# A change to a kernel

A Trainium2 kernel in raw Bass. Each change is traced through the code before it is run; then its result is given, and at the end why.

## The inputs

From the reference program:

~~~python
D_MODEL = 1024
BATCH = 1
SEQ = 1024
DEPTH = 1
CHUNK = 64
N_Q_HEADS = 8
N_KV_HEADS = 2
GQA_GROUP = N_Q_HEADS // N_KV_HEADS
HEAD_DIM = 64
ATT_WIDTH = N_Q_HEADS * HEAD_DIM
ATT_KV_WIDTH = N_KV_HEADS * HEAD_DIM
WINDOW = 128
BAND_CHUNKS = WINDOW // CHUNK
ROPE_THETA = 10000.0
DN_HEADS = 4
DN_HEAD_DIM = 128
DN_WIDTH = DN_HEADS * DN_HEAD_DIM
DN_QKV = 3 * DN_WIDTH
CONV_K = 4
D_FF = 4 * D_MODEL
N_BRANCHES = 2
IN_SPLITS = (ATT_WIDTH, ATT_KV_WIDTH, ATT_KV_WIDTH, DN_QKV, DN_HEADS, DN_HEADS, DN_WIDTH, N_BRANCHES * D_MODEL)
IN_COLS = int(sum(IN_SPLITS))
SPLIT_POINTS = tuple(int(v) for v in np.cumsum(IN_SPLITS)[:-1])
DEEPNORM_ALPHA = (2 * DEPTH) ** 0.25
DEEPNORM_BETA = (8 * DEPTH) ** -0.25
LN_EPS = 1e-5
RMS_EPS = 1e-6
kernel_name = "hybrid_swa_sink_gated_deltanet_deepnorm"
_drawn_inputs = setup_inputs
def setup_inputs(seed: int = 0) -> dict:
    key = jax.random.key(seed)
    ks = jax.random.split(key, 16)
    L = DEPTH
    nrm = jax.random.normal
    x = nrm(ks[0], (BATCH, SEQ, D_MODEL), jnp.float32)
    w_in = nrm(ks[1], (L, D_MODEL, IN_COLS), jnp.float32) * D_MODEL ** -0.5
    attn_sink = nrm(ks[2], (L, N_Q_HEADS), jnp.float32) * 0.5
    conv_w = nrm(ks[3], (L, CONV_K, DN_QKV), jnp.float32) * CONV_K ** -0.5
    a_log = jnp.log(jax.random.uniform(ks[4], (L, DN_HEADS), jnp.float32, minval=1.0, maxval=16.0))
    dt = jnp.exp(jax.random.uniform(ks[5], (L, DN_HEADS), jnp.float32, minval=math.log(1e-3), maxval=math.log(1e-1)))
    dt_bias = dt + jnp.log(-jnp.expm1(-dt))
    dn_norm_w = 1.0 + 0.1 * nrm(ks[6], (L, DN_HEAD_DIM), jnp.float32)
    w_branch_attn = nrm(ks[7], (L, ATT_WIDTH, D_MODEL), jnp.float32) * ATT_WIDTH ** -0.5
    w_branch_dn = nrm(ks[8], (L, DN_WIDTH, D_MODEL), jnp.float32) * DN_WIDTH ** -0.5
    w_out = nrm(ks[9], (L, D_MODEL, D_MODEL), jnp.float32) * (D_MODEL ** -0.5) * DEEPNORM_BETA
    ln1_g = 1.0 + 0.1 * nrm(ks[10], (L, D_MODEL), jnp.float32)
    ln1_b = 0.02 * nrm(ks[11], (L, D_MODEL), jnp.float32)
    w_up = nrm(ks[12], (L, D_MODEL, D_FF), jnp.float32) * D_MODEL ** -0.5
    w_down = nrm(ks[13], (L, D_FF, D_MODEL), jnp.float32) * (D_FF ** -0.5) * DEEPNORM_BETA
    ln2_g = 1.0 + 0.1 * nrm(ks[14], (L, D_MODEL), jnp.float32)
    ln2_b = 0.02 * nrm(ks[15], (L, D_MODEL), jnp.float32)
    return {'x': x, 'w_in': w_in, 'attn_sink': attn_sink, 'conv_w': conv_w, 'a_log': a_log, 'dt_bias': dt_bias, 'dn_norm_w': dn_norm_w, 'w_branch_attn': w_branch_attn, 'w_branch_dn': w_branch_dn, 'w_out': w_out, 'ln1_g': ln1_g, 'ln1_b': ln1_b, 'w_up': w_up, 'w_down': w_down, 'ln2_g': ln2_g, 'ln2_b': ln2_b}
def setup_inputs(seed=0):
    import zlib
    import numpy as np
    out = dict(_drawn_inputs(seed))
    spreads = {}
    factors = {'attn_sink': 8.0, 'a_log': 3.564, 'dn_norm_w': 3.307, 'ln1_b': 2.714, 'ln2_b': 2.878}
    for name, (base, spread) in spreads.items():
        noise = np.random.default_rng([zlib.crc32(name.encode()), seed]).standard_normal(out[name].shape)
        drawn = base * np.exp(spread * noise) if base else spread * noise
        out[name] = __import__('jax').numpy.asarray(drawn.astype(out[name].dtype))
    for name, factor in factors.items():
        out[name] = (out[name] * factor).astype(out[name].dtype)
    return out
~~~

## The kernel

This version passes the check below. Parts that the changes do not touch are left out, as marked.

~~~python
from contextlib import ExitStack
import numpy as np
import concourse.bass as bass
from concourse import mybir
F32 = mybir.dt.float32
F32R = mybir.dt.float32r
I32 = mybir.dt.int32
ALU = mybir.AluOpType
ACT = mybir.ActivationFunctionType
AX = mybir.AxisListType.X
P = 128
D = 1024
S = 1024
KT = D // P
NT = S // P
HALF = S // 2
CH = 64
HD = 64
NH = 4
FF = 4 * D
# ... lines 21 to 27 left out
B_OUT = B_BR + KT
B_FFN = B_OUT + KT
# ... lines 30 to 39 stand in the diff
LN_EPS, RMS_EPS = 1e-5, 1e-6
QSCALE = float(P) ** -0.5
# ... lines 42 to 44 left out
G_RAW, G_CUM, G_BETA, G_NBEG, G_EG, G_EGL, G_SDE, G_SDO, G_MASK = 0, 4, 8, 12, 16, 20, 24, 28, 32
NV = 36
C_ID, C_UB, C_MU, C_ML, C_LV, C_ONE = 0, 1, 2, 3, 4, 10
NC = 11
# ... lines 49 to 56 stand in the diff
    c = np.zeros((P, NC, P), np.float32)
    c[:, C_ID] = np.eye(P)
# ... lines 59 to 75 left out
def hybrid_block(nc, A, out):
    with ExitStack() as ctx:
        base = 16512
        def at(name, kb, shape, dt=F32, extra=0):
            return nc.alloc_sbuf_tensor_at(name, shape, dt, offset=base + kb * KB + extra)
        def sem(name):
            return ctx.enter_context(nc.semaphore(name))
        park = nc.dram_tensor("park", [N_PARK, P, PAD + S], F32, kind="Internal").ap()
        vpark = nc.dram_tensor("vpark", [PAD + S, P], F32, kind="Internal").ap()
        xpark = nc.dram_tensor("xpark", [NT, P, D], F32, kind="Internal").ap()
        hpark = nc.dram_tensor("hpark", [NP, P, 7, HALF], F32, kind="Internal").ap()
# ... lines 87 to 141 left out
        mm_ = worka("mm", 512, [P, NH, P])
# ... lines 143 to 147 left out
        gta = [at(f"gta{q}", 80, [P, S], extra=8192 * q) for q in range(2)]
        gtb = [at(f"gtb{q}", 84, [P, S], extra=8192 * q) for q in range(2)]
        mg = at("mg", 0, [P, NT, 2, KT, P], F32R)
        acc = at("acc", 0, [P, NT, 2, D])
        hq = [at(f"hq{e}", 16 * e, [P, 8, HALF]) for e in range(2)]
# ... lines 153 to 172 stand in the diff
        sll = [at(f"sll{s}", SLOT_KB[s] + 4, [P, KT, P], F32R) for s in range(8)]
        raw = [at(f"raw{s}", 192 + 4 * s, [P, KT * P]) for s in range(2)]
        cst = at("cst", 200, [P, NC, P])
        G = at("G", 200, [P, NT, NV], extra=5632)
        o = [5632 + 4 * NT * NV]
        def small(name, shape, dt=F32):
            r = at(name, 200, shape, dt, extra=o[0])
# ... lines 180 to 201 left out
        bst = at("bst", 200, [P, NT, 2, 6], extra=4608)
        bmv = at("bmv", 200, [P, NT, 2], extra=4992)
        lva, lrs, lnt, nmr = [at(name, 200, [P, NT], extra=5056 + 32 * i) for i, name in enumerate(("lva", "lrs", "lnt", "nmr"))]
        ps = [ctx.enter_context(nc.psum_tensor(f"ps{i}", [P, 512], F32)) for i in range(8)]
# ... lines 206 to 213 left out
        w_raw_in = [sem(f"w_raw_in{i}") for i in range(2)]
        w_hi = sem("w_hi")
        w_ready = sem("w_ready")
        uni_mm = sem("uni_mm")
        uni_out = sem("uni_out")
        x_in = [sem(f"x_in{i}") for i in range(NT)]
# ... lines 220 to 307 left out
        out_used = sem("out_used")
        oz_mm = sem("oz_mm")
        z_ok = sem("z_ok")
        gb_in = sem("gb_in")
        x1_ok = sem("x1_ok")
# ... lines 313 to 334 stand in the diff
        ln2_ok = sem("ln2_ok")
        st_ok = sem("st_ok")
        nrm_ok = sem("nrm_ok")
        g_ok = sem("g_ok")
        gb2_in = sem("gb2_in")
# ... lines 340 to 345 stand in the diff
            def load_w(n, slot):
                if not (isinstance(n, int) and n < 2):
                    sp.wait_ge(w_ready, n - 1)
                src = A["wblk"][n, :, :] if isinstance(n, int) else A["wblk"][bass.ds(n, 1), :, :].rearrange("a p c -> p (a c)")
                sp.dma_start(raw[slot][:, :], src).then_inc(w_raw_in[slot], 16)
# ... lines 351 to 357 left out
            def load_qk(t):
# ... lines 359 to 369 left out
                sp.dma_start(cs[:, :, :], A["rope"][:, :, bass.ds(t * P, 192)]).then_inc(bt_in, 16)
# ... lines 371 to 429 left out
            for c in range(KT):
# ... lines 431 to 435 left out
                load_w(B_BR + 4 + c, c % 2 ^ B_BR % 2)
            for n in range(B_OUT + 4, B_FFN):
                load_w(n, n % 2)
            sp.wait_ge(uni_mm, 2 * B_OUT)
            for t in range(NT):
                if t == NT - 1:
# ... lines 442 to 505 stand in the diff
                sp.dma_start(out[t * P:(t + 1) * P, :], zt[t][:, :]).then_inc(res_out, 16)
            t = NT - 1
            for n in range(2):
                sp.wait_ge(ln2_ok, 2 * t + n + 1)
                sp.dma_start(out[t * P:(t + 1) * P, n * 512:(n + 1) * 512], zt[t][:, n * 512:(n + 1) * 512]).then_inc(res_out, 16)
# ... lines 511 to 517 left out
        def _(pool):
            def split(m, rawslot, hi, lo, n=None):
                n = 2 * m + rawslot if n is None else n
                pool.wait_ge(w_raw_in[rawslot], 16 * m + 16)
                pool.sem_inc(waited, 1)
# ... lines 523 to 529 stand in the diff
                pool.wait_ge(uni_mm, 4 * m + (2 * s - 2))
                split(m, s, ring2h[s], ring2l[s])
            def rope(t):
# ... lines 533 to 544 left out
                for e, r in enumerate((slice(0, CH), slice(CH, P))):
                    if e == 1:
                        pool.wait_ge(rope_low, t + 1)
                    for c in range(2):
                        ins = pool.tensor_tensor(qb[r, c, :, r], qraw[r, :, c * CH:(c + 1) * CH], qsw[r, :, c * CH:(c + 1) * CH], ALU.add)
                    ins.then_inc(rope_low if e == 0 else rope_ok, 1)
# ... lines 551 to 586 left out
        def _(act):
            cp = lambda o_, i_: act.activation(o_, i_, ACT.Copy)
# ... lines 589 to 711 left out
            def b_osq(t):
                act.wait_ge(o_mm, 2 * t + 2)
                for r, bank in ((slice(CH, P), O0h), (slice(0, CH), C0h)):
                    for h in range(NH):
                        ins = act.activation(osb[r, h, :], bank[r, h, :], ACT.Square, accum_out=ssb[r, h:h + 1])
# ... lines 717 to 763 left out
            for h in range(2):
                for k in range(2 * NH):
# ... lines 766 to 771 left out
                    cp(yh[:, k, sl], y[:, k, sl]).then_inc(ysp_h, 1)
            for c in range(KT):
# ... lines 774 to 777 left out
                for h in range(2):
                    act.wait_ge(mg_a, 2 * c + h + 1)
                    cp(mg[:, 4 * h:4 * h + 4, 0, c, :], gta[q][:, h * HALF:(h + 1) * HALF].rearrange("p (t s) -> p t s", t=4)).then_inc(mg_h, 1)
            def norm(t):
                act.wait_ge(st_ok, t + 1)
                act.activation(acc[:, t, 1, :], acc[:, t, 0, :], ACT.Identity, bias=nmr[:, t:t + 1], scale=lrs[:, t:t + 1]).then_inc(nrm_ok, 1)
            def x1_hi(t):
                for n in range(2):
# ... lines 786 to 793 stand in the diff
            norm(5)
            x1_hi(0)
            x1_hi(1)
            x1_hi(2)
            up_split(0)
# ... lines 799 to 806 stand in the diff
                u = 4 * q + j
                act.wait_ge(up_mm, u + 1)
# ... lines 809 to 842 stand in the diff
            def chain(ins):
                ins.then_inc(chain_step, 1)
                done["n"] += 1
                dve.wait_ge(chain_step, done["base"] + done["n"])
            tt = dve.tensor_tensor
            def newton(v, y_, t_):
                chain(dve.tensor_scalar(t_.bitcast(I32), v.bitcast(I32), 1, None, ALU.logical_shift_right))
                chain(dve.tensor_scalar(y_.bitcast(I32), t_.bitcast(I32), -1.0, MAGIC, ALU.mult, ALU.add))
                chain(tt(t_, y_, y_, ALU.mult))
                chain(tt(t_, t_, v, ALU.mult))
                chain(dve.scalar_tensor_tensor(out=t_, in0=t_, scalar=-10.0 / 3.0, in1=t_, op0=ALU.add, op1=ALU.mult))
                chain(dve.scalar_tensor_tensor(out=y_, in0=t_, scalar=5.0, in1=y_, op0=ALU.add, op1=ALU.mult))
# ... lines 855 to 860 left out
            for t in range(NT):
                dve.wait_ge(xh_ok, t + 1)
                sl = slice(t * P, (t + 1) * P)
                tt(xl[:, :, sl], xraw[:, :, sl], xh[:, :, sl].bitcast(F32), ALU.subtract).then_inc(xl_ok, 1)
# ... lines 865 to 870 left out
            def conv(b, p, first):
# ... lines 872 to 876 left out
                for k in range(1, 4):
                    ins = dve.scalar_tensor_tensor(out=cacc[p][:, :], in0=cb[p][:, k:k + S], scalar=w(k), in1=cacc[p][:, :], op0=ALU.mult, op1=ALU.add)
# ... lines 879 to 943 left out
            def a_m(t, p):
                dve.wait_ge(e_ok, t + 1)
                dve.wait_ge(kk_mm, t + 1)
                for h in range(NH):
                    ins = dve.scalar_tensor_tensor(out=mm_[:, h, :], in0=A0h[:, h, :], scalar=gs[p][:, G_BETA + h:G_BETA + h + 1],
# ... lines 949 to 988 left out
            def b_state(t, c, p):
                dve.wait_ge(ds_mm, 2 * t + (c + 1))
                g = G_SDE if c == 0 else G_SDO
                for h in range(NH):
                    ins = dve.scalar_tensor_tensor(out=st[:, h, :], in0=st[:, h, :], scalar=gs[p][:, g + h:g + h + 1],
# ... lines 994 to 1001 left out
            def b_yd(t):
                dve.wait_ge(ont_mm, t + 1)
                dve.wait_ge(bs_in, 16 * t + 16)
                for c in range(2):
                    ins = dve.scalar_tensor_tensor(out=y[:, NH:2 * NH, bass.ds(t * P + c * CH, CH)], in0=O0h[:, :, (1 - c) * CH:(2 - c) * CH],
# ... lines 1007 to 1059 left out
            for c in range(KT):
                q = c % 2
                dve.wait_ge(sg_ok, c + 1)
                for h in range(2):
# ... lines 1064 to 1069 left out
                    tt(mg[:, 4 * h:4 * h + 4, 1, c, :], gta[q][:, sl].rearrange("p (t s) -> p t s", t=4),
                       mg[:, 4 * h:4 * h + 4, 0, c, :].bitcast(F32), ALU.subtract).then_inc(mg_l, 1)
# ... lines 1072 to 1080 left out
            def combine(t):
                dve.wait_ge(x_in[t], 32)
                for n in range(2):
                    dve.wait_ge(oz_mm, 2 * t + n + 1)
                    bank = 2 * t + n if t < 4 else 2 * (t % 2) + n
                    ns = slice(n * 512, (n + 1) * 512)
                    dve.scalar_tensor_tensor(out=acc[:, t, 0, ns], in0=xres[t][:, ns], scalar=ALPHA, in1=ps[bank][:, :],
                                             op0=ALU.mult, op1=ALU.add).then_inc(z_ok, 1)
                dve.wait_ge(z_ok, 2 * t + 2)
            def scale1(t):
# ... lines 1091 to 1093 left out
                tt(acc[:, t, 1, :], acc[:, t, 1, :], lngb[:, 0, :], ALU.mult).then_inc(g_ok, 1)
            def x1_lo(t):
                for n in range(2):
                    dve.wait_ge(x1h_ok, 2 * t + n + 1)
                    tt(x1[:, t, 1, 4 * n:4 * n + 4, :], hv(ps[4 + 2 * (t % 2) + n]), x1[:, t, 0, 4 * n:4 * n + 4, :].bitcast(F32), ALU.subtract).then_inc(x1l_ok, 1)
# ... lines 1099 to 1105 left out
            def offset1(t):
                dve.wait_ge(g_ok, t + 1)
# ... lines 1108 to 1114 stand in the diff
                    x1_lo(2)
                stats(t)
                deviation(t, t + 1)
                if t >= 5:
# ... lines 1119 to 1127 stand in the diff
                tt(r, r, r, ALU.mult).then_inc(hsq_ok, 1)
            def up_sums(q):
                h = lambda k: hq[q % 2][:, k, :]
                dve.wait_ge(hsq_ok, 4 * q + 4)
                chain(tt(h(Q_S1), h(Q_A21), h(Q_A22), ALU.subtract))
# ... lines 1133 to 1203 stand in the diff
                for t in range(a, b):
                    ins = dve.bn_aggr(bmv[:, t, :], bst[:, t, :, :].rearrange("p a b -> p (a b)"))
                chain(ins)
                chain(dve.tensor_scalar(lva[:, a:b], bmv[:, a:b, 1], LN_EPS, None, ALU.add))
                newton(lva[:, a:b], lrs[:, a:b], lnt[:, a:b])
            def finish(t, parts=((0, D),)):
                for a, b in parts:
# ... lines 1211 to 1245 stand in the diff
        @block.tensor
        def _(pe):
            mm = pe.matmul
            def three(outp, lh, ll, rh, rl, start, stop):
                mm(outp, lh, rh, start=start, stop=False)
                mm(outp, lh, rl, start=False, stop=False)
                return mm(outp, ll, rh, start=False, stop=stop)
            for t in range(NT):
                if t == 0:
                    pe.wait_ge(wav_in, 16)
                pe.wait_ge(x_in[t], 16)
                if t >= 2:
                    pe.wait_ge(av_out, t - 1)
                for k in range(KT):
                    last = mm(ps[4 + t % 2][:, 0:AVW], xraw[:, k, t * P:(t + 1) * P], wavraw[:, k, :], start=(k == 0), stop=(k == KT - 1))
                last.then_inc(av_mm, 1)
            def project(b, s, banks, lag, part=None, start_wait=True):
                for h in range(2):
                    if h == 0:
                        pe.wait_ge(w_ready, b + 1)
# ... lines 1266 to 1286 left out
            class Fill:
                def __init__(self, blocks, lag1):
                    self.blocks, self.pos, self.lag1 = blocks, 0, lag1
                def __call__(self, n):
                    for _ in range(n):
# ... lines 1292 to 1304 left out
                        ins = mm(ps[h][:, :], w, x_, start=(r == 0), stop=(r == 23))
# ... lines 1306 to 1518 left out
            for k, tiles in [(k, (t, t + 1)) for t in (0, 2) for k in range(3)] + [(k, range(4)) for k in range(3, KT)]:
# ... lines 1520 to 1525 left out
                for t in tiles:
                    for n in range(2):
                        ns = slice(n * 512, (n + 1) * 512)
                        last = three(ps[2 * t + n][:, :], mg[:, t, 0, k, :], mg[:, t, 1, k, :], wh[k][:, ns], wl[k][:, ns], k == 0, k == KT - 1)
                        if k == KT - 1:
                            last.then_inc(oz_mm, 1)
            def out_tile(t, inside=None):
                bank = 2 * (t % 2)
# ... lines 1534 to 1536 left out
                for k in range(KT):
                    for n in range(2):
                        ns = slice(n * 512, (n + 1) * 512)
                        last = three(ps[bank + n][:, :], mg[:, t, 0, k, :], mg[:, t, 1, k, :], wh[k][:, ns], wl[k][:, ns], k == 0, k == KT - 1)
                        if k == KT - 1:
                            last.then_inc(oz_mm, 1)
                    if t == NT - 1 and k < KT - 1:
                        last.then_inc(out_used, 1)
                    if inside and k == 4:
                        inside()
            def x1_t(t):
# ... lines 1548 to 1550 left out
                else:
                    pe.wait_ge(x1l_ok, 2 * t - 2)
                for n in range(2):
                    for k in range(4):
                        last = pe.transpose(hv(ps[4 + 2 * (t % 2) + n])[:, k, :], acc[:, t, 1, (4 * n + k) * P:(4 * n + k + 1) * P], ident)
# ... lines 1556 to 1561 left out
            x1_t(2)
            out_tile(7, lambda: x1_t(3))
# ... lines 1564 to 1569 stand in the diff
                    pe.wait_ge(z_ok, 14 if j < 2 else 16)
                    pe.wait_ge(x1l_ok, 8 if h == 0 else 16)
                else:
# ... lines 1573 to 1579 stand in the diff
                for j in range(4):
                    up(q, j)
                    if q == 0 and j < 3:
# ... lines 1583 to 1613 stand in the diff
    import concourse.bacc as bacc
    from concourse.bass_utils import run_bass_kernel_spmd
# ... lines 1616 to 1619 left out
    col = {k: w[:, a:b] for k, (a, b) in _SPLITS.items()}
# ... lines 1621 to 1625 left out
    down = f(w_down)[0].reshape(FF // P, P, D)
    ffn = np.concatenate([np.concatenate([up[4 * g:4 * g + 4], down[4 * g:4 * g + 4]]) for g in range(NG)])
    wblk = np.concatenate([col_blocks(cols), f(w_out)[0].reshape(KT, P, D), ffn])
# ... lines 1629 to 1642 left out
    ins = {k: nc.dram_tensor("in_" + k, list(v.shape), mybir.dt.from_np(v.dtype), kind="ExternalInput").ap() for k, v in arrays.items()}
# ... lines 1644 to 1647 left out
~~~

## The check

Each version is built for the chip and then run in the instruction-level simulator with its race detector on. The run must end, and the outputs must be finite and agree with the reference within bounds. A version can fail by a data race, a semaphore race, a deadlock, NaN or inf, wrong values, a read of memory that it has not written, or a refusal by the build. The simulator fills memory that was never written with NaN and refuses most reads of bytes that still belong to an earlier tile. The race detector takes semaphore waits and drains, with what follows from them, as order. Queue order serves between TensorE's matmuls and transposes, except in the row-tile case below; on another engine it does not order a compute instruction's write after an earlier compute instruction's read, whatever the distance. It also counts as data races, when nothing orders them, two engines on one PSUM bank and 32-partition quadrant, reads included; two matmuls from different row tiles of one tiling mode into one bank and quadrant; and two Pool instructions in which different Q7 cores both read or both write the same 16 partitions, the cores being counted from each operand's start partition. A wait on an engine's compute instruction covers its earlier compute instructions. Most reads of SBUF or PSUM bytes last written under another tensor's name are refused, padding included.

## Change 1, to the kernel above

~~~diff
--- before.py
+++ after.py
@@ -30,10 +30,13 @@
 NG = FF // (4 * P)
 NF = FF // P
 NP = NF // 2
+N_STEP, N_LAST = 7 * NP, 8
+N_RUN = N_STEP - N_LAST
 Q_A11, Q_A12, Q_A22, Q_S1, Q_S2, Q_S3, Q_S4, Q_A21 = range(8)
-PASSES = [(Q_A11, "B11"), (Q_S1, "T1"), (Q_S3, "T3"), (Q_S2, "T2"), (Q_A12, "B21"), (Q_S4, "B22"), (Q_A22, "T4")]
-RAW_OF_PASS = ["B11", "B12", "B22", None, "B21", None, None]
-NSR, NTR = 5, 4
+PASSES = [(Q_A11, "B11"), (Q_S1, "T1"), (Q_S2, "T2"), (Q_S4, "B22"), (Q_S3, "T3"), (Q_A12, "B21"), (Q_A22, "T4")]
+HOME = {"B11": "B11", "T1": "B12", "T2": "B12", "B22": "B22", "T3": "B11", "B21": "B21", "T4": "B12"}
+NSR, NTR = 6, 4
+T_ADD0 = {"T1": 8, "T2": 24, "T3": 40, "T4": 56}
 PAD = CH
 AVW = P + 2 * NH
 ALPHA = 2.0 ** 0.25
@@ -49,8 +52,8 @@
 KB = 1024
 SLOT_KB = [160, 168, 64, 72, 184, 176, 80, 88]
 RING2_KB = [176, 184]
-B11_KB = [192, 194, 196, 198] + [64 + 2 * i for i in range(12)]
-Z_KB = [160 + 4 * t for t in range(8)]
+UP_SLOT = [0, 1, 4, 5]
+S_KB = [32, 36, 40, 44, 192, 196]
 def constants():
     i = np.arange(P)
     same = (i[:, None] // CH) == (i[None, :] // CH)
@@ -153,20 +156,21 @@
         x1 = at("x1", 96, [P, NT, 2, KT, P], F32R)
         lngb = at("lngb", 152, [P, 2, D])
         xres = [at(f"xres{t}", 96 + 8 * t, [P, D])[:, :] for t in range(NT - 1)] + [at("xres7", 200, [P, D], extra=512)[:, :]]
-        wraw = [at(f"wraw{s_}", SLOT_KB[s_] + 4, [P, KT, P]) for s_ in range(8)]
-        S_KB = [32, 36, 40, 44, 88]
+        wraw = [at(f"wraw{s_}", SLOT_KB[j] + 4, [P, KT, P]) for s_, j in enumerate(UP_SLOT)]
         sraw = [at(f"sraw{s_}", kb, [P, HALF]) for s_, kb in enumerate(S_KB)]
         slow = [at(f"slow{s_}", kb, [P, HALF], F32R) for s_, kb in enumerate(S_KB)]
         shi = [at(f"shi{s_}", kb, [P, HALF], F32R, extra=2048) for s_, kb in enumerate(S_KB)]
-        traw = [at(f"traw{s_}", 48 + 4 * s_, [P, HALF]) for s_ in range(NTR)]
         tlow = [at(f"tlow{s_}", 48 + 4 * s_, [P, HALF], F32R) for s_ in range(NTR)]
         thi = [at(f"thi{s_}", 48 + 4 * s_, [P, HALF], F32R, extra=2048) for s_ in range(NTR)]
-        down = {"B11": [at(f"b11_{i}", kb, [P, HALF]) for i, kb in enumerate(B11_KB)],
-                "B12": [at(f"b12_{i}", 2 * i, [P, HALF]) for i in range(NP)],
-                "B22": [at(f"b22_{i}", 96 + 2 * i, [P, HALF]) for i in range(NP)],
-                "B21": [at(f"b21_{i}", 128 + 2 * i, [P, HALF]) for i in range(NP)]}
-        zt = [at(f"zt{t}", kb, [P, D]) for t, kb in enumerate(Z_KB)]
-        ln2gb = at("ln2gb", 96, [P, 2, D])
+        b_kb = {"B12": 0, "B11": 64, "B22": 96, "B21": 128}
+        down = {k: [at(f"{k.lower()}_{i}", kb + 2 * i, [P, HALF]) for i in range(NP)] for k, kb in b_kb.items()}
+        sraw += [at(f"lsraw{i}", b_kb["B22"] + 4 * i, [P, HALF]) for i in range(N_LAST)]
+        slow += [at(f"lslow{i}", b_kb["B22"] + 4 * i, [P, HALF], F32R) for i in range(N_LAST)]
+        shi += [at(f"lshi{i}", b_kb["B22"] + 4 * i, [P, HALF], F32R, extra=2048) for i in range(N_LAST)]
+        tlow += [at(f"ltlow{i}", b_kb["B12"] + 2 * (NP - N_LAST + i), [P, HALF], F32R) for i in range(N_LAST)]
+        thi += [at(f"lthi{i}", b_kb["B21"] + 2 * i, [P, HALF], F32R) for i in range(N_LAST)]
+        zt = [at(f"zt{t}", 160 + 4 * t, [P, D]) for t in range(NT)]
+        ln2gb = at("ln2gb", b_kb["B11"], [P, 2, D])
         ring2h = [at(f"ring2h{s}", RING2_KB[s], [P, KT, P], F32R) for s in range(2)]
         ring2l = [at(f"ring2l{s}", RING2_KB[s] + 4, [P, KT, P], F32R) for s in range(2)]
         slh = [at(f"slh{s}", SLOT_KB[s], [P, KT, P], F32R) for s in range(8)]
@@ -313,22 +317,26 @@
         x1t_mm = sem("x1t_mm")
         x1h_ok = sem("x1h_ok")
         x1l_ok = sem("x1l_ok")
-        up_in = [sem(f"up_in{i}") for i in range(8)]
+        up_in = [sem(f"up_in{i}") for i in range(4)]
         up_hi = sem("up_hi")
         up_w = sem("up_w")
         up_mm = sem("up_mm")
         rl_ok = sem("rl_ok")
         hsq_ok = sem("hsq_ok")
         hs_ok = sem("hs_ok")
-        xp_out = sem("xp_out")
+        xp_out = [sem(f"xp_out{i}") for i in range(2)]
         h_out = [sem(f"h_out{i}") for i in range(2)]
+        b11_in = sem("b11_in")
         dn_ld = [sem(f"dn_ld{i}") for i in range(NSR)]
-        zx_in = sem("zx_in")
         sh_ok = sem("sh_ok")
         th_ok = sem("th_ok")
         ta_ok = sem("ta_ok")
         sl_ok = sem("sl_ok")
         tl_ok = sem("tl_ok")
+        lsh_ok = sem("lsh_ok")
+        lth_ok = sem("lth_ok")
+        lsl_ok = sem("lsl_ok")
+        ltl_ok = sem("ltl_ok")
         dstep = sem("dstep")
         dtile = sem("dtile")
         fl_ok = sem("fl_ok")
@@ -340,6 +348,14 @@
         res_out = sem("res_out")
         cb0_ok = sem("cb0_ok")
         waited = sem("waited")
+        T_ADDS = ("T1", "T2", "T3", "T4")
+        LAST_S0, LAST_T0 = 80, 92
+        def loads(n):
+            count = 0
+            for m in range(n % NSR, n + 1, NSR):
+                extra = sum(a <= m < a + NP for a in (6, 22, 48)) + sum(a <= m < a + 4 for a in (8, 24, 40, 68))
+                count += 1 + (extra if m >= NSR else 0)
+            return count
         block = ctx.enter_context(nc.Block())
         @block.sync
         def _(sp):
@@ -442,64 +458,76 @@
                     sp.wait_ge(mg_l, 2 * KT)
                     sp.dma_start(lngb[:, :, :], A["ln1"]).then_inc(gb_in, 16)
                 sp.dma_start(xres[t], A["x"][t * P:(t + 1) * P, :]).then_inc(x_in[t], 16)
+            load_w(B_FFN, B_FFN % 2)
+            load_w(B_FFN + 1, (B_FFN + 1) % 2)
             def store_x1(t):
                 sp.wait_ge(x1_ok, t + 1)
-                sp.dma_start(xpark[t, :, :], acc[:, t, 1, :]).then_inc(xp_out, 16)
+                sp.dma_start(xpark[t, :, :], acc[:, t, 1, :]).then_inc(xp_out[t // 4], 16)
             def load_up(n):
-                j = n % 8
-                if n < 7:
-                    sp.wait_ge(out_used, n + 1)
-                elif n == 7:
-                    sp.wait_ge(oz_mm, 2 * NT)
+                if n < 4:
+                    sp.wait_ge(out_used, UP_SLOT[n] + 1)
                 else:
-                    sp.wait_ge(up_mm, 4 * ((n - 8) // 2) + 3 + n % 2)
+                    sp.wait_ge(up_mm, 4 * ((n - 4) // 2) + 3 + n % 2)
                 blk = B_FFN + 8 * (n // 4) + n % 4
-                sp.dma_start(wraw[j][:, :, :].rearrange("p k c -> p (k c)"), A["wblk"][blk, :, :]).then_inc(up_in[j], 16)
+                sp.dma_start(wraw[n % 4][:, :, :].rearrange("p k c -> p (k c)"), A["wblk"][blk, :, :]).then_inc(up_in[n % 4], 16)
             def store_h(q):
                 e = q % 2
                 sp.wait_ge(hsq_ok, 4 * q + 4)
                 sp.dma_start(hpark[q, :, 0:3, :], hq[e][:, 0:3, :]).then_inc(h_out[e], 16)
                 sp.wait_ge(hs_ok, q + 1)
                 sp.dma_start(hpark[q, :, 3:7, :], hq[e][:, 3:7, :]).then_inc(h_out[e], 16)
+            def down_block(kind, i):
+                f, half = 2 * i + (kind[1] == "2"), int(kind[2]) - 1
+                return A["wblk"][B_FFN + 8 * (f // 4) + 4 + f % 4, :, half * HALF:(half + 1) * HALF]
+            def load_down(kind, i, done):
+                sp.dma_start(down[kind][i][:, :], down_block(kind, i)).then_inc(done, 16)
+            def load_s(n):
+                j, i = divmod(n, NP)
+                if j == 0:
+                    sp.wait_ge(h_out[i % 2], 32 * (i // 2 + 1))
+                if n < N_RUN:
+                    sp.dma_start(sraw[n % NSR][:, :], hpark[i, :, PASSES[j][0], :]).then_inc(dn_ld[n % NSR], 16)
+                else:
+                    sp.dma_start(sraw[NSR + n - N_RUN][:, :], hpark[i, :, PASSES[j][0], :]).then_inc(x_in[n - N_RUN], 16)
             for t in range(6):
                 store_x1(t)
-            for n in range(4):
-                load_up(n)
+            load_up(2)
+            load_up(3)
             store_x1(6)
-            for n in range(4, 8):
-                load_up(n)
             store_x1(7)
             for q in range(NP):
-                for n in (2 * q + 8, 2 * q + 9):
+                for n in (2 * q + 4, 2 * q + 5):
                     if n < NF:
                         load_up(n)
                 store_h(q)
-            def down_block(kind, i):
-                f, half = 2 * i + (kind[1] == "2"), int(kind[2]) - 1
-                return A["wblk"][B_FFN + 8 * (f // 4) + 4 + f % 4, :, half * HALF:(half + 1) * HALF]
-            def load_step(n):
-                j, i = divmod(n, NP)
-                kind, s = RAW_OF_PASS[j], n % NSR
-                if n == 4:
-                    sp.wait_ge(up_mm, 4 * NP)
-                if n >= NSR:
-                    sp.wait_ge(dstep, n - NSR + 1)
-                if n < NP:
-                    sp.wait_ge(h_out[i % 2], 32 * (i // 2 + 1))
-                if n == NP:
+                if q < 8:
+                    load_down("B11", 2 * q, b11_in)
+                    load_down("B11", 2 * q + 1, b11_in)
+                if q == 8:
+                    sp.wait_ge(xp_out[0], 16 * 4)
+                    sp.wait_ge(xp_out[1], 16 * 4)
+                if 8 < q <= 8 + NSR:
+                    load_s(q - 9)
+            for n in range(NSR, N_RUN):
+                sp.wait_ge(dstep, n - NSR + 1)
+                load_s(n)
+                done = dn_ld[n % NSR]
+                if n == 6:
                     sp.wait_ge(h_out[0], 16 * NP)
                     sp.wait_ge(h_out[1], 16 * NP)
-                sp.dma_start(sraw[s][:, :], hpark[i, :, PASSES[j][0], :]).then_inc(dn_ld[s], 16)
-                if kind is not None:
-                    sp.dma_start(down[kind][i][:, :], down_block(kind, i)).then_inc(dn_ld[s], 16)
-            for n in range(7 * NP):
-                load_step(n)
-                if n == NP - 3:
-                    sp.wait_ge(xp_out, 16 * NT)
-                    for t in range(NT):
-                        sp.dma_start(zt[t][:, :], xpark[t, :, :]).then_inc(zx_in, 16)
-                if n == 6 * NP + NSR:
-                    sp.wait_ge(dstep, 6 * NP)
+                if 6 <= n < 6 + NP:
+                    load_down("B12", n - 6, done)
+                if 22 <= n < 22 + NP:
+                    load_down("B22", n - 22, done)
+                if 48 <= n < 48 + NP:
+                    load_down("B21", n - 48, done)
+                for n0, t0, half in ((8, 0, 0), (40, 0, 1), (24, 4, 1), (68, 4, 0)):
+                    if n0 <= n < n0 + 4:
+                        t, hs = t0 + n - n0, slice(half * HALF, (half + 1) * HALF)
+                        sp.dma_start(zt[t][:, hs], xpark[t, :, hs]).then_inc(done, 16)
+                if 72 <= n < 72 + N_LAST:
+                    load_s(N_RUN + n - 72)
+                if n == 88:
                     sp.dma_start(ln2gb[:, :, :], A["ln2"]).then_inc(gb2_in, 16)
             for t in range(NT - 1):
                 sp.wait_ge(ln2_ok, 2 * t + 2)
@@ -523,7 +551,9 @@
                 src = raw[rawslot][:, :].rearrange("p (k c) -> p k c", k=KT)
                 pool.tensor_copy(hi[:, :, :], src).then_inc(w_hi, 1)
                 pool.wait_ge(w_hi, n + 1)
-                pool.tensor_tensor(lo[:, :, :], src, hi[:, :, :].bitcast(F32), ALU.subtract).then_inc(w_ready, 1)
+                for k in range(0, KT, 2):
+                    ins = pool.tensor_tensor(lo[:, k:k + 2, :], src[:, k:k + 2, :], hi[:, k:k + 2, :].bitcast(F32), ALU.subtract)
+                ins.then_inc(w_ready, 1)
             split(0, 0, ring2h[0], ring2l[0])
             split(0, 1, ring2h[1], ring2l[1])
             def split_ring(m, s):
@@ -786,8 +816,14 @@
                     act.wait_ge(x1t_mm, 2 * t + n + 1)
                     cp(x1[:, t, 0, 4 * n:4 * n + 4, :], hv(ps[4 + 2 * (t % 2) + n])).then_inc(x1h_ok, 1)
             def up_split(n):
-                act.wait_ge(up_in[n % 8], 16 * (n // 8) + 16)
-                cp(slh[n % 8][:, :, :], wraw[n % 8][:, :, :]).then_inc(up_hi, 1)
+                if n < 2:
+                    b = B_FFN + n
+                    act.wait_ge(w_raw_in[b % 2], 16 * (b // 2) + 16)
+                    act.wait_ge(out_used, n + 1)
+                    cp(slh[n][:, :, :], raw[b % 2][:, :].rearrange("p (k c) -> p k c", k=KT)).then_inc(up_hi, 1)
+                else:
+                    act.wait_ge(up_in[n % 4], 16 * ((n - 2 * (n % 4 < 2)) // 4 + (n % 4 > 1)) + 16 * (n % 4 < 2))
+                    cp(slh[UP_SLOT[n % 4]][:, :, :], wraw[n % 4][:, :, :]).then_inc(up_hi, 1)
             for t in range(4):
                 norm(t)
             norm(4)
@@ -799,8 +835,6 @@
             up_split(1)
             x1_hi(3)
             norm(6)
-            up_split(2)
-            up_split(3)
             x1_hi(4)
             norm(7)
             def up_relu(q, j):
@@ -809,34 +843,53 @@
                 if j == 0 and q >= 2:
                     act.wait_ge(h_out[q % 2], 32 * (q // 2))
                 act.activation(hq[q % 2][:, (Q_A11, Q_A12, Q_A21, Q_A22)[j], :], ps[j][:, :], ACT.Relu).then_inc(rl_ok, 1)
+            def down_s(n):
+                if n < N_RUN:
+                    s = n % NSR
+                    act.wait_ge(dn_ld[s], 16 * loads(n))
+                    cp(shi[s][:, :], sraw[s][:, :]).then_inc(sh_ok, 1)
+                else:
+                    i = n - N_RUN
+                    act.wait_ge(x_in[i], 48)
+                    cp(shi[NSR + i][:, :], sraw[NSR + i][:, :]).then_inc(lsh_ok, 1)
+            def down_t(n):
+                j, i = divmod(n, NP)
+                kind = PASSES[j][1]
+                src = down[HOME[kind]][i]
+                if n == 0:
+                    act.wait_ge(b11_in, 16 * NP)
+                if kind in T_ADDS:
+                    act.wait_ge(ta_ok, NP * T_ADDS.index(kind) + i + 1)
+                if n < N_RUN:
+                    if n >= NTR:
+                        act.wait_ge(dstep, n - NTR + 1)
+                    cp(thi[n % NTR][:, :], src[:, :]).then_inc(th_ok, 1)
+                else:
+                    act.wait_ge(tl_ok, 5 * NP + N_LAST)
+                    act.wait_ge(dstep, 5 * NP + N_LAST)
+                    cp(thi[NTR + n - N_RUN][:, :], src[:, :]).then_inc(lth_ok, 1)
             for q in range(NP):
                 for j in range(4):
                     if q == 0 and j == 0:
-                        act.wait_ge(xp_out, 16 * 4)
+                        act.wait_ge(xp_out[0], 16 * 4)
                     up_relu(q, j)
                     if q == 0 and j < 3:
                         for t in ((5, 6), (7,), ())[j]:
                             x1_hi(t)
-                    if j >= 2:
-                        n = 2 * q + 2 + j
+                    if (j < 2 if q else j >= 2):
+                        n = 2 * q + 2 + j % 2
                         if n < NF:
                             up_split(n)
-            def down_hi(n):
-                j, i = divmod(n, NP)
-                s, m = n % NSR, n % NTR
-                loads = sum(2 if RAW_OF_PASS[k // NP] else 1 for k in range(s, n + 1, NSR))
-                act.wait_ge(dn_ld[s], 16 * loads)
-                cp(shi[s][:, :], sraw[s][:, :]).then_inc(sh_ok, 1)
-                kind = PASSES[j][1]
-                if n >= NTR:
-                    act.wait_ge(dstep, n - NTR + 1)
-                if kind[0] == "T":
-                    act.wait_ge(ta_ok, sum(PASSES[k // NP][1][0] == "T" for k in range(n + 1)))
-                src = traw[m] if kind in ("T1", "T4") else down[{"T3": "B12", "T2": "B12"}.get(kind, kind)][i]
-                cp(thi[m][:, :], src[:, :]).then_inc(th_ok, 1)
-            act.wait_ge(up_mm, 4 * NP)
-            for n in range(7 * NP):
-                down_hi(n)
+                    if q == NP - 1 and j < 3:
+                        down_s(j)
+                        down_t(j)
+            for n in range(3, N_RUN):
+                down_s(n)
+                down_t(n)
+                if LAST_S0 <= n < LAST_S0 + N_LAST:
+                    down_s(N_RUN + n - LAST_S0)
+                if LAST_T0 <= n < LAST_T0 + N_LAST:
+                    down_t(N_RUN + n - LAST_T0)
         @block.vector
         def _(dve):
             done = {"n": 0, "base": 0}
@@ -1108,7 +1161,15 @@
                 if t == 4:
                     dve.wait_ge(x1_ok, 4)
                 tt(acc[:, t, 1, :], acc[:, t, 1, :], lngb[:, 1, :], ALU.add).then_inc(x1_ok, 1)
+            def up_lo(n):
+                dve.wait_ge(up_hi, n + 1)
+                src = raw[(B_FFN + n) % 2][:, :].rearrange("p (k c) -> p k c", k=KT) if n < 2 else wraw[n % 4][:, :, :]
+                j = UP_SLOT[n % 4]
+                tt(sll[j][:, :, :], src, slh[j][:, :, :].bitcast(F32), ALU.subtract).then_inc(up_w, 1)
             for t in range(4, NT):
+                if t == 7:
+                    up_lo(0)
+                    up_lo(1)
                 combine(t)
                 if t == 6:
                     x1_lo(1)
@@ -1119,9 +1180,6 @@
                     x1_lo({5: 0, 6: 3, 7: 4}[t])
                 scale1(t)
                 offset1(t)
-            def up_lo(n):
-                dve.wait_ge(up_hi, n + 1)
-                tt(sll[n % 8][:, :, :], wraw[n % 8][:, :, :], slh[n % 8][:, :, :].bitcast(F32), ALU.subtract).then_inc(up_w, 1)
             def up_square(q, j):
                 r = hq[q % 2][:, (Q_A11, Q_A12, Q_A21, Q_A22)[j], :]
                 dve.wait_ge(rl_ok, 4 * q + j + 1)
@@ -1133,71 +1191,58 @@
                 tt(h(Q_S3), h(Q_A11), h(Q_A21), ALU.subtract)
                 chain(tt(h(Q_S2), h(Q_S1), h(Q_A11), ALU.subtract))
                 tt(h(Q_S4), h(Q_S2), h(Q_A12), ALU.add).then_inc(hs_ok, 1)
-            for n in range(4):
-                up_lo(n)
+            def t_add(kind, i):
+                b = lambda k: down[k][i][:, :]
+                dve.wait_ge(ta_ok, NP * (T_ADDS.index(kind) - 1) + i + 1) if kind != "T1" else None
+                if kind == "T1":
+                    ins = tt(b("B12"), b("B12"), b("B11"), ALU.add)
+                elif kind == "T2":
+                    ins = tt(b("B12"), b("B12"), b("B22"), ALU.add)
+                elif kind == "T3":
+                    ins = tt(b("B11"), b("B12"), b("B11"), ALU.subtract)
+                else:
+                    ins = tt(b("B12"), b("B12"), b("B21"), ALU.add)
+                ins.then_inc(ta_ok, 1)
+            def lo_s(n):
+                last = n >= N_RUN
+                s = NSR + n - N_RUN if last else n % NSR
+                dve.wait_ge(lsh_ok if last else sh_ok, n - N_RUN + 1 if last else n + 1)
+                tt(slow[s][:, :], sraw[s][:, :], shi[s][:, :].bitcast(F32), ALU.subtract).then_inc(lsl_ok if last else sl_ok, 1)
+            def lo_t(n):
+                last = n >= N_RUN
+                m = NTR + n - N_RUN if last else n % NTR
+                src = down[HOME[PASSES[n // NP][1]]][n % NP]
+                dve.wait_ge(lth_ok if last else th_ok, n - N_RUN + 1 if last else n + 1)
+                tt(tlow[m][:, :], src[:, :], thi[m][:, :].bitcast(F32), ALU.subtract).then_inc(ltl_ok if last else tl_ok, 1)
             for q in range(NP):
                 for j in range(4):
                     up_square(q, j)
                     if q == 0 and j < 3:
                         for t in ((5, 6), (7,), ())[j]:
                             x1_lo(t)
-                    if j >= 2:
-                        n = 2 * q + 2 + j
+                    if (j < 2 if q else j >= 2):
+                        n = 2 * q + 2 + j % 2
                         if n < NF:
                             up_lo(n)
+                    if q == NP - 1 and j < 3:
+                        lo_s(j)
+                        lo_t(j)
                 up_sums(q)
-            def t_add(n):
-                j, i = divmod(n, NP)
-                kind, m = PASSES[j][1], n % NTR
-                b = lambda k: down[k][i][:, :]
-                if n >= NTR and kind in ("T1", "T4"):
-                    dve.wait_ge(dstep, n - NTR + 1)
-                if kind == "T1":
-                    s = n % NSR
-                    dve.wait_ge(dn_ld[s], 16 * sum(2 if RAW_OF_PASS[k // NP] else 1 for k in range(s, n + 1, NSR)))
-                    tt(traw[m][:, :], b("B11"), b("B12"), ALU.add).then_inc(ta_ok, 1)
-                elif kind == "T3":
-                    s = n % NSR
-                    dve.wait_ge(dn_ld[s], 16 * sum(2 if RAW_OF_PASS[k // NP] else 1 for k in range(s, n + 1, NSR)))
-                    tt(b("B12"), b("B12"), b("B22"), ALU.add).then_inc(ta_ok, 1)
-                elif kind == "T2":
-                    tt(b("B12"), b("B12"), b("B11"), ALU.add).then_inc(ta_ok, 1)
-                elif kind == "T4":
-                    tt(traw[m][:, :], b("B12"), b("B21"), ALU.add).then_inc(ta_ok, 1)
-            def down_lo(n):
-                j, i = divmod(n, NP)
-                s, m = n % NSR, n % NTR
-                kind = PASSES[j][1]
-                dve.wait_ge(sh_ok, n + 1)
-                tt(slow[s][:, :], sraw[s][:, :], shi[s][:, :].bitcast(F32), ALU.subtract).then_inc(sl_ok, 1)
-                src = traw[m] if kind in ("T1", "T4") else down[{"T3": "B12", "T2": "B12"}.get(kind, kind)][i]
-                dve.wait_ge(th_ok, n + 1)
-                tt(tlow[m][:, :], src[:, :], thi[m][:, :].bitcast(F32), ALU.subtract).then_inc(tl_ok, 1)
-            quad = lambda t, k: zt[t + 4 * (k > 2)][:, (0, HALF)[k % 2 == 0]:][:, 0:HALF]
-            Z11, Z12, Z21, Z22 = 1, 2, 3, 4
-            TERMS = [((Z11, ALU.add), (Z12, ALU.subtract), (Z21, ALU.add), (Z22, ALU.subtract)),
-                     ((Z12, ALU.add), (Z22, ALU.add)),
-                     ((Z21, ALU.add), (Z22, ALU.subtract)),
-                     ((Z12, ALU.subtract), (Z21, ALU.add), (Z22, ALU.subtract)),
-                     ((Z11, ALU.add),), ((Z12, ALU.add),), ((Z21, ALU.add),)]
-            def flush(j, t, k):
-                quadrant, op = TERMS[j][k]
-                z = quad(t, quadrant)
-                bank = ps[4 * (j % 2) + t][:, :]
-                if t == 0 and k == 0:
-                    if j < 6:
-                        dve.wait_ge(dstep, NP * (j + 1))
-                    if j == 0:
-                        dve.wait_ge(zx_in, 16 * NT)
-                    else:
-                        dve.wait_ge(fl_ok, 4 * sum(len(x) for x in TERMS[:j]))
-                if j == 6:
+            quad = lambda r, t, half: zt[4 * r + t][:, half * HALF:(half + 1) * HALF]
+            FLUSH = [(0, 0, ALU.add, True), (1, 1, ALU.add, True), (0, 1, ALU.subtract, True), (0, 1, ALU.add, False),
+                     (1, 1, ALU.subtract, False), (0, 0, ALU.add, False), (1, 0, ALU.add, True)]
+            def flush(j, t):
+                r, half, op, fresh = FLUSH[j]
+                z, bank = quad(r, t, half), ps[4 * (1 - j % 2) + t][:, :]
+                if j < 6:
+                    dve.wait_ge(dstep, NP * (j + 1))
+                else:
                     dve.wait_ge(dtile, t + 1)
-                if j == 0:
+                if fresh:
                     dve.scalar_tensor_tensor(out=z, in0=z, scalar=ALPHA, in1=bank, op0=ALU.mult, op1=op).then_inc(fl_ok, 1)
                 else:
+                    dve.wait_ge(fl_ok, {3: 12, 4: 8, 5: 4}[j])
                     tt(z, z, bank, op).then_inc(fl_ok, 1)
-            N_FLUSH = 4 * sum(len(x) for x in TERMS)
             def half_stats(t, n):
                 dve.bn_stats(bst[:, t, n, :], zt[t][:, n * HALF:(n + 1) * HALF])
             def deviation2(a, b):
@@ -1211,35 +1256,35 @@
                     z = zt[t][:, a:b]
                     chain(dve.scalar_tensor_tensor(out=z, in0=z, scalar=bmv[:, t, 0:1], in1=ln2gb[:, 0, a:b], op0=ALU.subtract, op1=ALU.mult))
                     dve.scalar_tensor_tensor(out=z, in0=z, scalar=lrs[:, t:t + 1], in1=ln2gb[:, 1, a:b], op0=ALU.mult, op1=ALU.add).then_inc(ln2_ok, 2 // len(parts))
-            n_steps = 7 * NP
-            todo = []
-            for n in range(n_steps):
+            for n in range(3, N_RUN):
                 j, i = divmod(n, NP)
-                if n == 0:
-                    t_add(0)
-                if n + 1 < n_steps:
-                    t_add(n + 1)
-                down_lo(n)
-                if j:
-                    terms = len(TERMS[j - 1])
-                    if i < 4 * terms:
-                        flush(j - 1, i // terms, i % terms)
-                if j == 6:
-                    if i == 4:
-                        dve.wait_ge(fl_ok, N_FLUSH - 4)
-                        for t in range(4):
-                            half_stats(t, 0)
-                            half_stats(t, 1)
-                    if i == 6:
-                        for t in range(4, NT):
-                            half_stats(t, 1)
-                        deviation2(0, 4)
-                        dve.wait_ge(gb2_in, 16)
-                    if 8 <= i < 12:
-                        finish(i - 8)
+                lo_s(n)
+                lo_t(n)
+                for kind in T_ADDS:
+                    if T_ADD0[kind] <= n < T_ADD0[kind] + NP:
+                        t_add(kind, n - T_ADD0[kind])
+                if j and 4 <= i < 8:
+                    flush(j - 1, i - 4)
+                if 72 <= n < 76:
+                    dve.wait_ge(fl_ok, 16)
+                    half_stats(n - 72, 1)
+                if 88 <= n < 92:
+                    dve.wait_ge(fl_ok, 20)
+                    half_stats(n - 84, 1)
+                if LAST_S0 <= n < LAST_S0 + N_LAST:
+                    lo_s(N_RUN + n - LAST_S0)
+                if LAST_T0 <= n < LAST_T0 + N_LAST:
+                    lo_t(N_RUN + n - LAST_T0)
+            dve.wait_ge(fl_ok, 24)
+            for t in range(4):
+                half_stats(t, 0)
+            deviation2(0, 4)
+            dve.wait_ge(gb2_in, 16)
+            for t in range(4):
+                finish(t)
             for t in range(4, NT):
-                flush(6, t - 4, 0)
-                dve.wait_ge(fl_ok, N_FLUSH - 7 + t)
+                flush(6, t - 4)
+                dve.wait_ge(fl_ok, 21 + t)
                 chain(dve.bn_stats(bst[:, t, 0, :], zt[t][:, 0:HALF]))
                 deviation2(t, t + 1)
                 finish(t, ((0, D),) if t < NT - 1 else ((0, HALF), (HALF, D)))
@@ -1564,6 +1609,7 @@
             x1_t(4)
             def up(q, j):
                 h, f = j // 2, 2 * q + j % 2
+                slot = UP_SLOT[f % 4]
                 if h == 0:
                     pe.wait_ge(up_w, f + 1)
                 if q == 0:
@@ -1573,7 +1619,7 @@
                     pe.wait_ge(rl_ok, 4 * q + j - 3)
                 hs = slice(4 * h, 4 * h + 4)
                 for k in range(KT):
-                    last = three(ps[j][:, :].rearrange("p (t s) -> p t s", t=4), slh[f % 8][:, k, :], sll[f % 8][:, k, :],
+                    last = three(ps[j][:, :].rearrange("p (t s) -> p t s", t=4), slh[slot][:, k, :], sll[slot][:, k, :],
                                  x1[:, hs, 0, k, :], x1[:, hs, 1, k, :], k == 0, k == KT - 1)
                 last.then_inc(up_mm, 1)
             for q in range(NP):
@@ -1583,31 +1629,30 @@
                         for t in ((5, 6), (7,), ())[j]:
                             x1_t(t)
             def product(n, t, first, final):
-                bank = ps[4 * (n // NP % 2) + t]
-                s, m = n % NSR, n % NTR
+                outp = ps[4 * (1 - n // NP % 2) + t][:, :]
+                s, m = (n % NSR, n % NTR) if n < N_RUN else (NSR + n - N_RUN, NTR + n - N_RUN)
                 ts = slice(t * P, (t + 1) * P)
-                return three(bank[:, :], shi[s][:, ts], slow[s][:, ts], thi[m][:, :], tlow[m][:, :], first, final)
-            n_fl = [0, 16, 24, 32, 44, 48, 52]
-            def operands(n):
+                mm(outp, shi[s][:, ts], thi[m][:, :], start=first, stop=False, skip_group_check=True)
+                mm(outp, shi[s][:, ts], tlow[m][:, :], start=False, stop=False, skip_group_check=True)
+                return mm(outp, slow[s][:, ts], thi[m][:, :], start=False, stop=final, skip_group_check=True)
+            for n in range(N_RUN):
+                j, i = divmod(n, NP)
                 pe.wait_ge(sl_ok, n + 1)
                 pe.wait_ge(tl_ok, n + 1)
-            for n in range(7 * NP - NTR):
-                j, i = divmod(n, NP)
-                operands(n)
-                if i == 0:
-                    if j == 0:
-                        pe.wait_ge(rl_ok, 4 * NP)
-                        pe.wait_ge(x1l_ok, 16)
-                    elif j >= 2:
-                        pe.wait_ge(fl_ok, n_fl[j - 1])
+                if n == 0:
+                    pe.wait_ge(x1l_ok, 16)
+                if n == NP:
+                    pe.wait_ge(rl_ok, 4 * NP)
                 for t in range(4):
-                    last = product(n, t, i == 0, i == NP - 1)
+                    if i == 0 and j >= 2:
+                        pe.wait_ge(fl_ok, 4 * (j - 2) + t + 1)
+                    last = product(n, t, i == 0 and j in (0, 1, 5), i == NP - 1)
                 last.then_inc(dstep, 1)
-            for n in range(7 * NP - NTR, 7 * NP):
-                operands(n)
+            pe.wait_ge(lsl_ok, N_LAST)
+            pe.wait_ge(ltl_ok, N_LAST)
             for t in range(4):
-                for n in range(7 * NP - NTR, 7 * NP):
-                    last = product(n, t, False, n == 7 * NP - 1)
+                for n in range(N_RUN, N_STEP):
+                    last = product(n, t, False, n == N_STEP - 1)
                 last.then_inc(dtile, 1)
 _SPLITS = dict(aq=(0, 512), ak=(512, 640), av=(640, 768), dn=(768, 2304), beta=(2304, 2308), da=(2308, 2312), dz=(2312, 2824), gate=(2824, 4872))
 def kernel(x, w_in, attn_sink, conv_w, a_log, dt_bias, dn_norm_w, w_branch_attn, w_branch_dn, w_out, ln1_g, ln1_b, w_up, w_down, ln2_g, ln2_b):
~~~

### Trace

1. The hunks, in order.
- Constants: `N_STEP`=112, `N_LAST`=8, `N_RUN`=104, new `PASSES` order, `HOME`, `NSR`=6, `T_ADD0`, `UP_SLOT`, `S_KB`.
- SBUF: `wraw` falls to 4 slots and `traw` goes. The `down` buffers are B12 at 0, B11 at 64, B22 at 96 and B21 at 128 KB. The last eight steps get their own s/t buffers, `zt` sits at 160 and `ln2gb` on B11.
- Semaphores: `up_in` x4, `xp_out` x2, `b11_in`, and `lsh_ok`, `lth_ok`, `lsl_ok`, `ltl_ok`. `loads(n)` is added.
- SP: blocks `B_FFN` and `B_FFN+1` go through `raw`; the loads are rescheduled.
- Pool: the subtract of `split` is cut in four.
- ACT: `up_split`, `down_s`, `down_t`.
- DVE: `up_lo` moves earlier; new `t_add`, `lo_s`, `lo_t`, `flush` and statistics schedule.
- PE: slots by `UP_SLOT`, banks `4*(1-j%2)+t`, accumulation across passes.

2. Is the algebra right? S1=A21-A22, S2=S1-A11, S3=A11-A21, S4=S2+A12. `t_add` gives T1=B12+B11, T2=T1+B22, T3=T2-B11=B12+B22, T4=T2+B21. Banks 4-7 collect passes 0, 2, 4, 6: A11B11, +S2T2 (U2), +S3T3 (U3), +A22T4. Banks 0-3 collect S1T1, +S4B22, then a fresh A12B21. The result should be C11=A11B11+A12B21, C12=-U2+S1T1+S4B22, C22=S1T1-U3, C21=U3+A22T4. `FLUSH` has exactly those signs and quadrants, and each quadrant has one `fresh` entry, its first.

3. Does accumulation survive? `start` is true only for j in (0,1,5) at i=0. The Trainium skill's PSUM page says the bits stay set until the next `first_mm` there, so pass 2 adds to pass 0. Pass j waits `fl_ok` >= 4(j-2)+t+1, which is flush j-2 of tile t. Pass 0 waits `x1l_ok` 16 for banks 4-7 and pass 1 waits `rl_ok` 64 for banks 0-3. No bank is shared.

4. Up weights. `up_split(0)` waits `w_raw_in[b%2]` at 16*(b//2)+16, then `out_used` 1. Thresholds for n=2, 4, 6, 8 on `up_in` are 16, 16, 32, 32; the loads into those slots number 1, 1, 2, 2. `load_up(4)` waits `up_mm` 3 and `load_up(5)` waits 4, the last readers of blocks 0 and 1. The trips give n=2,3 at q=0, 4,5 at q=1 and 30,31 at q=14, complete before PE asks `up_w` f+1. Could `up_lo(0)` at t=7 deadlock? DVE at t=6 already runs `x1_lo(3)`, fed by ACT's `x1_hi(3)`, which stands after both `up_split` calls. It closes.

5. B11 loads at q<8 land on slots 2, 3, 6, 7. SP has seen `up_mm` 4, behind tile 7's matmuls. ACT waits `b11_in` 256, the full sum. `load_s(0..5)` at q=9..14 land at 32-48 KB (old `acc`) and 192-200 KB (`raw`), after both `xp_out` waits of 64 and after `up_w` was used. The `h_out` stores of one parity are ordered by the relu wait of 32*(q//2), so threshold 32*(i//2+1) is unambiguous.

6. `loads(n)`: n=0 gives 1; n=6 gives 1+2=3, and SP issues `load_s(6)` and B12[0] on `dn_ld[0]`. At n=8, slot 2 receives sraw, B12[2] and a `zt` half: 1+3=4. The next load on a slot waits `dstep` n+1, so counts do not mix. B12 over `hq` follows both `h_out` waits of 256.

7. In-place T sums. T1[i] at step 8+i reads B12[i], loaded at 6+i; DVE's `sh_ok` wait covers it. T2[i] at 24+i overwrites what `lo_t(16+i)` read. `th_ok` 25+i implies `dstep` 21+i, which implies `tl_ok` 21+i, so that DVE read is finished. T3 at 40+i and T4 at 56+i follow `ta_ok` and the same chain. ACT's thresholds 16*index+i+1 match.

8. Last eight. `lsraw` at SP steps 72..79 overlies B22, last used at step 63; `dstep` 67 is waited. `x_in[i]` 48 is 32 plus 16. `lthi[i]` overlies B21[0..7], last used at step 87; ACT waits `tl_ok` 88 and `dstep` 88. `ltlow[i]` is the source's own bytes, written after ACT's copy through `lth_ok`. `ln2gb` at step 88 follows `dstep` 83, past T3's step 79.

9. Flushes. `zt` halves arrive at 8..11, 24..27, 40..43, 68..71 and are used from 20, 36, 52 and the tail. Re-reads wait `fl_ok` 12, 8, 4. The tail waits 21+t = 25..28, after 24 earlier increments. It closes.

10. Statistics. `half_stats(t,1)` at 72..75 and 88..91 wait `fl_ok` 16 and 20. After the loop:
`dve.wait_ge(fl_ok, 24)`, four `half_stats(t, 0)`, then `deviation2(0, 4)`.
`half_stats` is only `dve.bn_stats(bst[:, t, n, :], ...)`, with no increment. `deviation2` opens with `dve.bn_aggr(bmv[:, t, :], bst[:, t, :, :]...)`; its first `chain` is after the `bn_aggr` loop. What orders `bst[:, 0, 0, :]`, written by `bn_stats`, with its read by `bn_aggr`? No wait lies between them. The `fl_ok` wait stands before the writes. The distance is four DVE instructions, and for t=3 the same.

11. Did the old placement have an order? There `half_stats(0..3)` ran at i=4 and `deviation2(0,4)` at i=6. At i=5 `t_add(n+1)` incremented `ta_ok` after the statistics. ACT waited on that count before its `th_ok` of step 6, and DVE waited on that `th_ok` before `deviation2`. So the old read was covered by a chain that this change removes. The tail's own tiles still write `chain(dve.bn_stats(...))` before `deviation2(t, t + 1)`, and their half-1 statistics are covered by the later chains.

12. Does queue order help? The Trainium skill's VectorE page says the DRAIN does not make a same-engine read after write safe, though one intervening DVE op removed the staleness it measured. The values may therefore be right on a chip. The check takes waits and drains as order and grants queue order only to TensorE, so this pair counts as unordered. That the detector forgives a distance of four is the one doubt.

13. Pool's four pieces use all partitions from the same start, and `w_ready` on the last covers the earlier ones. Nothing there.

14. Weighing: algebra, counts and slot reuse close. The single open place is the `bst` read after write on the Vector queue, present on every schedule. The forecast is a data race on `bst[:, 0:4, 0, :]` between `bn_stats` and `bn_aggr`.

Verdict before the run: it fails with a data race (chance of passing: 27 in 100).

### Result

The version failed with a data race.

~~~text
RaceCondition: Single-core race (core 0)
READ(bst_311) without proper synchronization with prior op WRITE(bst_311) which is DVE instruction #1472, but this READ is only synchronized with DVE instructions through #1471.
Prior Instruction I-5469 : DVE BNStats wait:S[fl_ok]>=24 out=[dt.float32@bst_311_set:[[96, 128], [1, 6]]] in=[dt.float32@zt0_258_set:[[1024, 128], [1, 512]]] 
Current Instruction I-5473 : DVE BNStatsAggregate out=[dt.float32@bmv_312_set:[[16, 128], [1, 2]]] in=[dt.float32@bst_311_set:[[96, 128], [1, 12]]] 
~~~

## Trying a fix

Step 10 found this: prior #1472 (I-5469) is `half_stats(0, 0)`, the first write after `fl_ok` 24. I-5473 is the first `bn_aggr`, reading twelve columns, synchronized only through #1471. The four new statistics need a completion wait, which `chain` supplies as in the tail.

~~~diff
--- before.py
+++ after.py
@@ -1278,5 +1278,5 @@
             dve.wait_ge(fl_ok, 24)
             for t in range(4):
-                half_stats(t, 0)
+                chain(dve.bn_stats(bst[:, t, 0, :], zt[t][:, 0:HALF]))
             deviation2(0, 4)
             dve.wait_ge(gb2_in, 16)
~~~

Each half-0 write now increments `chain_step`, and DVE waits for it before `bn_aggr`. The half-1 writes lie before #1472, so the reported coverage through #1471 already takes them in. The four extra increments go through the same running count, so later waits shift with them and no deadlock follows. What remains is the end of the kernel after this read: `finish`, the last flushes and the numerical comparison, which may hide a second fault. Chance of passing: 86 in 100.

The patched version passed the check.

The pass confirms that a completion wait after the four writes suffices for the check; it was not run on a chip. The patch cures the fault with more order than needed: one `chain` on tile 3's write would cover the other three. "The four new statistics" are not new: the kernel before change 1 ran `half_stats(t, 0)` at `i == 4`.

## Why change 1 failed

The check's rule decides the case, and the message confirms it: queue order on this engine does not order the read. Before the change, the round trip through ACT in step 11 protected these lines.

On a chip the harm is unclear. The Trainium skill's VectorE page calls such a read unsafe without a semaphore, yet one intervening DVE op removed the staleness it measured. Here three instructions lie between.

The trace in hindsight. The forecast was right. Step 10 decided it, and step 11 correctly names the old protection: `ta_ok`, then ACT, then `th_ok`. The result settles the doubt of step 12: the detector does not forgive a distance of four. The patched version keeps the algebra, slots, thresholds and flush counts that steps 2 to 9 closed. The deadlock argument of step 4 rests on printed lines: ACT's `x1_hi(3)` after both `up_split` calls, and DVE's `x1_lo(3)` at t=6.

To carry over. When a schedule change moves a compute producer or its consumer within the queue of one engine other than TensorE, look between the two for a drain, or for a wait that covers the producer: on its own completion, on that of a later compute instruction of its engine, or on another engine's step that waited for one of these. A wait on an earlier count, as `fl_ok` 24 here, does not cover it. The old place may have been ordered only through a round trip by another engine.
